# SBUF placement of the FFN's split weight and token-form buffers: group weight tiles get their own tensors at half-line offsets over the unit weight tiles

A Trainium2 kernel in raw Bass, reviewed for correctness before it was run.

## The reference

~~~python
import jax, jax.numpy as jnp
from jax import lax
import numpy as np
D_MODEL = 1024
BATCH = 1
SEQ = 512
DEPTH = 1
D_MIX = D_MODEL
D_HG = D_MIX // 2
HG_HEAD_DIM = 128
HG_HEADS = D_HG // HG_HEAD_DIM
D_RG = D_MIX - D_HG
RG_BLOCKS = 8
RG_BLOCK_DIM = D_RG // RG_BLOCKS
RG_CONV_W = 4
RG_CONV_LEFT = RG_CONV_W // 2
RG_C = 8.0
D_FF = 2816
CHUNK = 64
EPS = 1e-6
N_MOD = 9
IN_COLS = 5 * D_HG + 2 * D_RG
kernel_name = "hymba_hgrn2_rglru_macaron_adaln"
def rms_norm(x, gain):
    xf = x.astype(jnp.float32)
    y = xf * lax.rsqrt(jnp.mean(xf * xf, axis=-1, keepdims=True) + EPS)
    return (y * gain.astype(jnp.float32)).astype(x.dtype)
def modulate(h, shift, scale):
    return h * (1 + scale[:, None, :]) + shift[:, None, :]
def swiglu(h, w1, w3, w2):
    return (jax.nn.silu(h @ w1) * (h @ w3)) @ w2
def gla_chunk_scan(q, k, v, log_g):
    B, T, H, dk = q.shape
    dv = v.shape[-1]
    n = T // CHUNK
    def to_chunks(a):
        return a.astype(jnp.float32).reshape(B, n, CHUNK, H, a.shape[-1]).transpose(1, 0, 3, 2, 4)
    qc, kc, vc, gc = to_chunks(q), to_chunks(k), to_chunks(v), to_chunks(log_g)
    mask = jnp.tril(jnp.ones((CHUNK, CHUNK), dtype=bool))[:, :, None]
    def step(S, inp):
        qb, kb, vb, gb = inp
        b = jnp.cumsum(gb, axis=-2)
        b_last = b[..., -1:, :]
        o_inter = jnp.einsum('bhck,bhkv->bhcv', qb * jnp.exp(b), S)
        diff = b[..., :, None, :] - b[..., None, :, :]
        decay = jnp.exp(jnp.where(mask, diff, -jnp.inf))
        scores = jnp.einsum('bhtk,bhsk,bhtsk->bhts', qb, kb, decay)
        o = o_inter + jnp.einsum('bhts,bhsv->bhtv', scores, vb)
        S = (jnp.exp(b_last[..., 0, :])[..., None] * S
             + jnp.einsum('bhck,bhcv->bhkv', kb * jnp.exp(b_last - b), vb))
        return S, o
    S0 = jnp.zeros((B, H, dk, dv), jnp.float32)
    _, o = lax.scan(step, S0, (qc, kc, vc, gc))
    return o.transpose(1, 0, 3, 2, 4).reshape(B, T, H, dv).astype(q.dtype)
def layer_lower_bound(lb_param, layer):
    s = jax.nn.softmax(lb_param.astype(jnp.float32), axis=0)
    return (jnp.cumsum(s, axis=0) - s[0])[layer + 1]
def hgrn2_mixer(q_raw, f_fwd_raw, f_bwd_raw, i_raw, g_raw, lb_fwd, lb_bwd, norm_gain):
    B, T, _ = q_raw.shape
    split = lambda a: a.reshape(B, T, HG_HEADS, HG_HEAD_DIM)
    q = split(jax.nn.silu(q_raw))
    v = split(i_raw)
    def direction(f_raw, lb, reverse):
        f = lb + (1 - lb) * jax.nn.sigmoid(f_raw.astype(jnp.float32))
        k = split((1 - f).astype(q_raw.dtype))
        lg = split(jnp.log(f))
        if reverse:
            return gla_chunk_scan(q[:, ::-1], k[:, ::-1], v[:, ::-1], lg[:, ::-1])[:, ::-1]
        return gla_chunk_scan(q, k, v, lg)
    o = direction(f_fwd_raw, lb_fwd, False) + direction(f_bwd_raw, lb_bwd, True)
    o = rms_norm(o, norm_gain).reshape(B, T, D_HG)
    return o * jax.nn.silu(g_raw)
def centred_dwconv(x, w, b):
    y = lax.conv_general_dilated(
        x, w[:, None, :].astype(x.dtype), window_strides=(1,),
        padding=[(RG_CONV_LEFT, RG_CONV_W - 1 - RG_CONV_LEFT)],
        dimension_numbers=('NWC', 'WIO', 'NWC'), feature_group_count=x.shape[-1])
    return y + b
def rglru_direction(xc, w_a, b_a, w_x, b_x, lam, reverse):
    B, T, _ = xc.shape
    xf = xc.astype(jnp.float32)
    xb = xf.reshape(B, T, RG_BLOCKS, RG_BLOCK_DIM)
    r = jax.nn.sigmoid(jnp.einsum('btnd,nde->btne', xb, w_a.astype(jnp.float32)).reshape(B, T, D_RG)
                       + b_a.astype(jnp.float32))
    i = jax.nn.sigmoid(jnp.einsum('btnd,nde->btne', xb, w_x.astype(jnp.float32)).reshape(B, T, D_RG)
                       + b_x.astype(jnp.float32))
    log_a = -RG_C * r * jax.nn.softplus(-lam.astype(jnp.float32))
    a = jnp.exp(log_a)
    u = jnp.sqrt(-jnp.expm1(2 * log_a)) * (i * xf)
    def combine(e1, e2):
        a1, b1 = e1
        a2, b2 = e2
        return a1 * a2, a2 * b1 + b2
    _, h = lax.associative_scan(combine, (a, u), axis=1, reverse=reverse)
    return h
def rglru_mixer(rx, rgate, conv_w, conv_b,
                wa_f, ba_f, wx_f, bx_f, lam_f, wa_b, ba_b, wx_b, bx_b, lam_b):
    xc = centred_dwconv(rx, conv_w, conv_b)
    h = (rglru_direction(xc, wa_f, ba_f, wx_f, bx_f, lam_f, False)
         + rglru_direction(xc, wa_b, ba_b, wx_b, bx_b, lam_b, True))
    return h.astype(rx.dtype) * jax.nn.gelu(rgate)
def setup_inputs(seed: int = 0) -> dict:
    key = jax.random.key(seed)
    ks = jax.random.split(key, 40)
    f32 = jnp.float32
    nrm = lambda k, shape, fan_in: jax.random.normal(k, shape, f32) * (fan_in ** -0.5)
    gain = lambda k, shape: 1.0 + 0.05 * jax.random.normal(k, shape, f32)
    small = lambda k, shape: 0.01 * jax.random.normal(k, shape, f32)
    def lam_init(k):
        a_c = jax.random.uniform(k, (DEPTH, D_RG), f32, 0.9, 0.999)
        a0 = a_c ** (1.0 / RG_C)
        return jnp.log(a0) - jnp.log1p(-a0)
    return {
        "x": jax.random.normal(ks[0], (BATCH, SEQ, D_MODEL), f32),
        "c": jax.random.normal(ks[1], (BATCH, D_MODEL), f32),
        "w_ada": nrm(ks[2], (DEPTH, D_MODEL, N_MOD * D_MODEL), D_MODEL),
        "b_ada": small(ks[3], (DEPTH, N_MOD * D_MODEL)),
        "ffn1_norm": gain(ks[4], (DEPTH, D_MODEL)),
        "ffn1_w1": nrm(ks[5], (DEPTH, D_MODEL, D_FF), D_MODEL),
        "ffn1_w3": nrm(ks[6], (DEPTH, D_MODEL, D_FF), D_MODEL),
        "ffn1_w2": nrm(ks[7], (DEPTH, D_FF, D_MODEL), D_FF),
        "mix_norm": gain(ks[8], (DEPTH, D_MODEL)),
        "w_in": nrm(ks[9], (DEPTH, D_MODEL, IN_COLS), D_MODEL),
        "hg_lb_fwd": jax.random.normal(ks[10], (DEPTH + 1, D_HG), f32),
        "hg_lb_bwd": jax.random.normal(ks[11], (DEPTH + 1, D_HG), f32),
        "hg_out_norm": gain(ks[12], (DEPTH, HG_HEAD_DIM)),
        "rg_conv_w": nrm(ks[13], (DEPTH, RG_CONV_W, D_RG), RG_CONV_W),
        "rg_conv_b": small(ks[14], (DEPTH, D_RG)),
        "rg_wa_fwd": nrm(ks[15], (DEPTH, RG_BLOCKS, RG_BLOCK_DIM, RG_BLOCK_DIM), RG_BLOCK_DIM),
        "rg_ba_fwd": small(ks[16], (DEPTH, D_RG)),
        "rg_wx_fwd": nrm(ks[17], (DEPTH, RG_BLOCKS, RG_BLOCK_DIM, RG_BLOCK_DIM), RG_BLOCK_DIM),
        "rg_bx_fwd": small(ks[18], (DEPTH, D_RG)),
        "rg_lam_fwd": lam_init(ks[19]),
        "rg_wa_bwd": nrm(ks[20], (DEPTH, RG_BLOCKS, RG_BLOCK_DIM, RG_BLOCK_DIM), RG_BLOCK_DIM),
        "rg_ba_bwd": small(ks[21], (DEPTH, D_RG)),
        "rg_wx_bwd": nrm(ks[22], (DEPTH, RG_BLOCKS, RG_BLOCK_DIM, RG_BLOCK_DIM), RG_BLOCK_DIM),
        "rg_bx_bwd": small(ks[23], (DEPTH, D_RG)),
        "rg_lam_bwd": lam_init(ks[24]),
        "w_out": nrm(ks[25], (DEPTH, D_MIX, D_MODEL), D_MIX),
        "ffn2_norm": gain(ks[26], (DEPTH, D_MODEL)),
        "ffn2_w1": nrm(ks[27], (DEPTH, D_MODEL, D_FF), D_MODEL),
        "ffn2_w3": nrm(ks[28], (DEPTH, D_MODEL, D_FF), D_MODEL),
        "ffn2_w2": nrm(ks[29], (DEPTH, D_FF, D_MODEL), D_FF),
        "final_norm": gain(ks[30], (D_MODEL,)),
    }
def reference(x, c, w_ada, b_ada, ffn1_norm, ffn1_w1, ffn1_w3, ffn1_w2, mix_norm, w_in,
              hg_lb_fwd, hg_lb_bwd, hg_out_norm, rg_conv_w, rg_conv_b,
              rg_wa_fwd, rg_ba_fwd, rg_wx_fwd, rg_bx_fwd, rg_lam_fwd,
              rg_wa_bwd, rg_ba_bwd, rg_wx_bwd, rg_bx_bwd, rg_lam_bwd,
              w_out, ffn2_norm, ffn2_w1, ffn2_w3, ffn2_w2, final_norm):
    split_idx = [D_HG, 2 * D_HG, 3 * D_HG, 4 * D_HG, 5 * D_HG, 5 * D_HG + D_RG]
    for l in range(DEPTH):
        mod = jax.nn.silu(c) @ w_ada[l] + b_ada[l]
        sh1, sc1, g1, sh2, sc2, g2, sh3, sc3, g3 = jnp.split(mod, N_MOD, axis=-1)
        h = modulate(rms_norm(x, ffn1_norm[l]), sh1, sc1)
        x = x + 0.5 * g1[:, None, :] * swiglu(h, ffn1_w1[l], ffn1_w3[l], ffn1_w2[l])
        h = modulate(rms_norm(x, mix_norm[l]), sh2, sc2)
        z = h @ w_in[l]
        q_raw, f_fwd_raw, f_bwd_raw, i_raw, g_raw, rx, rgate = jnp.split(z, split_idx, axis=-1)
        o_hg = hgrn2_mixer(q_raw, f_fwd_raw, f_bwd_raw, i_raw, g_raw,
                           layer_lower_bound(hg_lb_fwd, l), layer_lower_bound(hg_lb_bwd, l),
                           hg_out_norm[l])
        o_rg = rglru_mixer(rx, rgate, rg_conv_w[l], rg_conv_b[l],
                           rg_wa_fwd[l], rg_ba_fwd[l], rg_wx_fwd[l], rg_bx_fwd[l], rg_lam_fwd[l],
                           rg_wa_bwd[l], rg_ba_bwd[l], rg_wx_bwd[l], rg_bx_bwd[l], rg_lam_bwd[l])
        y = jnp.concatenate([o_hg, o_rg], axis=-1) @ w_out[l]
        x = x + g2[:, None, :] * y
        h = modulate(rms_norm(x, ffn2_norm[l]), sh3, sc3)
        x = x + 0.5 * g3[:, None, :] * swiglu(h, ffn2_w1[l], ffn2_w3[l], ffn2_w2[l])
    return rms_norm(x, final_norm)
_drawn_inputs = setup_inputs
def setup_inputs(seed=0):
    import zlib
    import numpy as np
    out = dict(_drawn_inputs(seed))
    spreads = {}
    factors = {'ffn1_norm': 2.912,
     'hg_lb_fwd': 8.0,
     'hg_lb_bwd': 8.0,
     'hg_out_norm': 7.455,
     'rg_conv_b': 4.27,
     'rg_ba_fwd': 64.0,
     'rg_bx_fwd': 44.125,
     'rg_ba_bwd': 64.0,
     'rg_bx_bwd': 38.383,
     'ffn2_norm': 6.084}
    for name, (base, spread) in spreads.items():
        noise = np.random.default_rng([zlib.crc32(name.encode()), seed]).standard_normal(out[name].shape)
        drawn = base * np.exp(spread * noise) if base else spread * noise
        out[name] = __import__('jax').numpy.asarray(drawn.astype(out[name].dtype))
    for name, factor in factors.items():
        out[name] = (out[name] * factor).astype(out[name].dtype)
    return out
~~~

## The kernel before

This version passed the check below.

Parts that the change does not touch are left out, as marked.

~~~python
from contextlib import ExitStack
from itertools import islice
import numpy as np
import concourse.bass as bass
from concourse import mybir
F32 = mybir.dt.float32
F32R = mybir.dt.float32r
U8 = mybir.dt.uint8
ALU = mybir.AluOpType
ACT = mybir.ActivationFunctionType
P = 128
T = 512
HT = T // 2
D = 1024
FF = 2816
KD = D // P
KF = FF // P
TC = T // P
HEADS = 4
RT = 4
N_MOD = 9
EPS = 1e-6
UNIT = KD * P
HALF_LINE = 64
HALF_UNITS = KF // 2
PAIR_UNITS = HALF_UNITS - 4
LEVELS = (64, 32, 16, 8, 4, 2, 1)
PLAIN = 4
U_FFN1 = 0
U_DOWN1 = U_FFN1 + 2 * PLAIN
U_MIX = U_DOWN1 + KF
N_Z = 28
U_OUT = U_MIX + N_Z
U_FFN2 = U_OUT + 8
U_DOWN2 = U_FFN2 + 2 * PLAIN
N_UNITS = U_DOWN2 + KF
DOWN_AT = (U_DOWN1, U_DOWN2)
PAIRS = (KF - PLAIN) // 2
GROUPS = 2 * PAIRS
PRODUCTS = 7
B21, NT3, T1, NT4, T2, B12, B11 = range(PRODUCTS)
Z_UNITS = ([("v", 0), ("v", 1)] + [("rx", i) for i in range(4)] + [("v", 2), ("v", 3)]
           + [(w, 0) for w in "qfb"] + [("g", 0), ("g", 1)] + [(w, 1) for w in "qfb"] + [("g", 2), ("g", 3)]
           + [(w, 2) for w in "qfb"] + [("gate", 0), ("gate", 1)]
           + [(w, 3) for w in "qfb"] + [("gate", 2), ("gate", 3)])
EVACS = [sum(w != "v" for w, _ in Z_UNITS[:m + 1]) for m in range(len(Z_UNITS))]
TANH_MIN = -1.0 + 2.0 ** -24
OUT_BLOCKS = ([(k, o) for k in range(6) for o in range(4)] + [(k, o) for k in range(5) for o in (4, 5)]
              + [(k, o) for k in (6, 7) for o in range(4)] + [(k, o) for k in (5, 6, 7) for o in (4, 5)]
              + [(k, o) for o in (6, 7) for k in range(KD)])
Z_COLUMN = {"q": 0, "f": 512, "b": 1024, "v": 1536, "g": 2048, "rx": 2560, "gate": 3072}
BLOCKS = 4
LAST = BLOCKS - 1
COLUMNS = 32
DOWN_ROWS, MIX_ROWS = 40, 8
MODS = ("sc1", "sh1", "g1", "sh2", "sc2", "g2", "sh3", "sc3", "g3")
MOD_AT = {"sh1": 0, "sc1": 1, "g1": 2, "sh2": 3, "sc2": 4, "g2": 5, "sh3": 6, "sc3": 7, "g3": 8}
VEC = {}
_at = 0
for _name, _n in (("c", 8), ("b_ada", 72), ("norm0", 8), ("norm1", 8), ("norm2", 8), ("norm3", 8),
                  ("lb", 16), ("hg_norm", 1), ("conv_w", 16), ("conv_b", 4), ("ba", 8), ("bx", 8), ("lam", 8)):
    VEC[_name] = _at
    _at += _n
N_VEC = _at
def build(nc, xt, wu, ws, wada, c_rows, vecs_in, bd_in, consts_in, out):
    with ExitStack() as ctx:
        place = [nc.sbuf_base + (-nc.sbuf_base) % 64]
        def at(name, shape, dt, offset):
            n = int(np.prod(shape[1:])) * (1 if dt == U8 else 4)
            return nc.alloc_sbuf_tensor_at(name, shape, dt, offset=offset), offset + (n + 63) // 64 * 64
        def sb(name, shape, dt=F32):
            t, place[0] = at(name, shape, dt, place[0])
            return t
        def sem(name):
            return ctx.enter_context(nc.semaphore(name))
        x = sb("x", [P, KD, T])
        h_at = place[0]
        hhi = sb("hhi", [P, KD, T], F32R)
        hlo = sb("hlo", [P, KD, T], F32R)
        place[0] += HALF_LINE
        raw = sb("raw", [P, 2, UNIT])
        whi = sb("whi", [P, 2, UNIT], F32R)
        wlo = sb("wlo", [P, 2, UNIT], F32R)
        vecs = sb("vecs", [P, N_VEC])
        ident = sb("ident", [P, P])
        ones = sb("ones", [P, P])
        epst = sb("epst", [P, 1])
        cs32 = sb("cs32", [P, KD, COLUMNS])
        mods = sb("mods", [P, N_MOD * KD])
        scale = sb("scale", [P, 3 * KD])
        gates = sb("gates", [P, 3 * KD])
        rms = sb("rms", [P, TC])
        rinv = sb("rinv", [P, TC])
        tmp = sb("tmp", [P, 2, T])
        small = sb("small", [P, 136])
        sp4, nsp4 = small[:, 0:8], small[:, 8:16]
        lbm, omh = small[:, 16:24], small[:, 24:32]
        nomh, omk = small[:, 120:128], small[:, 128:136]
        half_b, half_gain = small[:, 56:72], small[:, 72:73]
        modt = sb("modt", [P, KD])
        arena = place[0]
        off = arena
        early, off = at("early", [P, BLOCKS, KD, T], F32, off)
        raw2, off = at("raw2", [P, 2, UNIT], F32, off)
        rows, _ = at("rows", [P, 2, T], F32, off)
        sq, _ = at("sq", [P, 4, T], F32, arena + 2 * KF * T * 4)
        outt, _ = at("outt", [P, KD, T], F32, h_at)
        off = arena
        ghi2, _ = at("ghi2", [P, KF, T], F32R, off)
        forms, off = at("forms", [P, 4, 2, KD // 2 * HT], F32R, off + PLAIN * T * 4)
        xs, off = at("xs", [P, 2, T], F32, off)
        sraw_a0, off = at("sraw_a0", [P, 4, T], F32, off)
        sraw_b0, off = at("sraw_b0", [P, T], F32, off)
        sraw_b1, off = at("sraw_b1", [P, T], F32, off)
        csr, _ = at("csr", [P, D], F32, off - 4 * D)
        ada = tuple(at(f"ada{i}", [P, D], F32, a)[0] for i, a in
                    enumerate((off - 12 * D, off - 8 * D, off, off + 4 * D)))
        hix, off = at("hix", [P, 3, T], F32R, off + HALF_LINE)
        lox, off = at("lox", [P, 3, T], F32R, off)
        sraw_a = (sraw_a0, raw[:].rearrange("p u (q n) -> p (u q) n", q=2))
        sraw_b = (sraw_b0, sraw_b1)
        g2_at = off + HALF_LINE
        g2, off = at("g2", [P, KF, T], F32, g2_at)
        glo2, _ = at("glo2", [P, KF, T], F32R, g2_at)
        h32, t_at = at("h32", [P, KD, T], F32, g2_at + PLAIN * T * 4)
        t32, _ = at("t32", [P, 4, KD // 2 * HT], F32, t_at)
        sq0, _ = at("sq0", [P, KD, T], F32, t_at)
        whi2, _ = at("whi2", [P, 2, UNIT], F32R, t_at)
        wlo2, _ = at("wlo2", [P, 2, UNIT], F32R, t_at + 2 * UNIT * 4)
        csr0, _ = at("csr0", [P, D], F32, t_at + 4 * UNIT * 4)
        c_at = off
        sq2, _ = at("sq2", [P, 4, T], F32, c_at)
        p1c, off = at("p1c", [P, 2, HT], F32, c_at)
        u2, off = at("u2", [P, HT], F32, off)
        u34, off = at("u34", [P, 2, HT], F32, off)
        csum, off = at("csum", [P, 2 * T], F32, off)
        silu2, off = at("silu2", [P, 2 * T], F32, off)
        silu_of, g32_of = silu2[:, 0:T], csum[:, 0:T]
        yhi, _ = at("yhi", [P, KD, T], F32R, h_at)
        ylo, _ = at("ylo", [P, KD, T], F32R, h_at + KD * T * 4)
        off = arena
        vn, off = at("vn", [P, TC, T], F32, off)
        pt, off = at("pt", [P, TC * TC, P], F32, off)
        w3, off = at("w3", [P, 2, 3, T], F32, off)
        cum, off = at("cum", [P, 2, 2, T], F32, off)
        dif, off = at("dif", [P, 2, 2, T], F32, off)
        dec, off = at("dec", [P, 2, 2, T], F32, off)
        qk, off = at("qk", [P, 2, 2, T], F32, off)
        lg, off = at("lg", [P, 2 * 517], F32, off)
        far, off = at("far", [P, 4, P], F32, off)
        tot, off = at("tot", [P, 2, TC], F32, off)
        etot, off = at("etot", [P, 2, 2, TC], F32, off)
        lgend, off = at("lgend", [P, TC], F32, off)
        masks, _ = at("masks", [P, 5, 32], U8, off)
        fine, _ = at("fine", [P, TC, 32], F32, off + 192)
        off += 7 * P
        resets, off = at("resets", [P, T], F32, off)
        osb, osq = tmp[:, 0, :], tmp[:, 1, :]
# ... lines 159 to 170 left out
        psum = ctx.enter_context(nc.psum_tensor("psum", [P, 8, T], F32))
# ... lines 172 to 180 left out
        def cols(hf):
            return slice(hf * HT, hf * HT + HT)
        def squares(n):
            return sq if n == 2 else sq2
        def half_sums(n, hf):
            return bank[6 + hf][:, 0:2]
        def half_rb(n, hf):
            return bank[6 + hf][:, 0:HT]
        def half_out(n, d, hf):
            return bank[(4, 5, 3, 4)[2 * hf + d - 6]][:, 0:HT]
        V_BANK = (2, 5, 3, 4)
        SQUARES_AT = (0, 8, 18, 26)
        ADDED_AT = (0, 4, 7, 11)
        USED_AT = (0, 3, 7, 10)
        ROOTS_AT = (0, 1, 3, 4)
        X_AT = (0, 0, 10, 18)
# ... lines 197 to 252 left out
        def mod(name, i=0, n=1):
            m = MODS.index(name) * KD + i
            return mods[:, m:m + n]
        SHIFT = ("sh1", "sh2", "sh3")
        STEPS = 4 + len(LEVELS)
        COARSE = (3, 4)
        W = 32
        PHASES, FINE = STEPS - 1, STEPS - 1 - COARSE[-1]
        STEPS_AT = ([[0], [1, 2]] + [[g + 1] for g in range(2, 10)],
                    [[0, 1], [2], [3, 4], [5, 6], [7], [8, 9], [10]])
        QG_COUNT = {z: 1 + sum(w in "qg" for w, _ in Z_UNITS[:m]) for m, z in enumerate(Z_UNITS) if z[0] in "qg"}
        Z_ACT_AT = ((0, 3, 5, 7, 8), (0, 3, 4, 6, 9), (0, 3, 5, 7, 9))
        Z_DVE_AT = ((2, 5, 5, 8, 10), (1, 4, 5, 8, 10), (1, 4, 5, 8, 10))
        def gate_bank(dr, ct):
            return 6 - 4 * (dr and ct % 2)
        def evac_wait(eng, h, s):
            if s <= COARSE[-1]:
                eng.wait_ge(blk_copied, 4 * h + min(s, 3) + 1)
            else:
                eng.wait_ge(blk_masked, (FINE + 1) * h + s - COARSE[-1])
        def quarter(j, s, q):
            if isinstance(j, int):
                return ws[8 * j + 4 * s + q]
            return ws[bass.ds(8 * j + (4 * s + q), 1)].rearrange("a p n -> p (a n)")
        def twice(ap):
            return ap.unsqueeze(1).broadcast_to([P, 2, T])
        def opens(j):
            return isinstance(j, int) and j % PAIRS == 0
        def pair(t, n, j):
            first = PLAIN - GROUPS * n
            if isinstance(j, int):
                return t[:, 2 * j + first:2 * j + first + 2, :].rearrange("p a t -> p (a t)")
            return t[:, bass.ds(2 * j + first, 2), :].rearrange("p a t -> p (a t)")
        def sum_bank(i, s):
            a = 4 - 4 * s
            b, half = ((a, 0), (a + 1, 0), (a + 1, 1), (a + 2, 0), (3, s), (a + 2, 1), (a, 0))[i]
            return bank[b][:, cols(half)]
        def three_banks(s):
            return psum[:, 5 - 4 * s:7 - 4 * s, :].rearrange("p b (h t) -> p (b h) t", h=2)
        hi4 = whi[:].rearrange("p u (q n) -> p (u q) n", q=2)
        lo4 = wlo[:].rearrange("p u (q n) -> p (u q) n", q=2)
        h_left, h_right = h32[:, :, 0:HT], h32[:, :, HT:T]
        def tokens(i, k):
            if i in (B21, B12, B11):
                return tuple(t[:, k + (4 if i == B21 else 0), cols(i == B12)] for t in (hhi, hlo))
            return tuple(forms[:, i - 1, p, k * HT:(k + 1) * HT] for p in range(2))
        FORM_ORDER = ((T1, 0), (NT3, 3), (T2, 1), (NT4, 2))
        def phase(h, s):
            return PHASES * h + (s if s < 4 else s - 1)
        def score_bank(h, s):
            return bank[4 + phase(h, s) % 2]
        def phase_before(h, s, n):
            p = phase(h, s) - n
            return (p // PHASES, (0, 1, 2, 4, 5, 6, 7, 8, 9, 10)[p % PHASES]) if p >= 0 else None
        def decays(h, e):
            return psum[:, 2:4, :] if 0 < h < 3 and e % 2 else dec[:, e % 2]
        block = ctx.enter_context(nc.Block())
        @block.sync
        def _(sp_):
            sp_.dma_start(vecs[:], vecs_in).then_inc(vecs_loaded, 16)
            sp_.dma_start(ident[:], consts_in[:, 0:P]).then_inc(vecs_loaded, 16)
            for i in range(4):
                n = KD // 4
                sp_.dma_start(x[:, n * i:n * i + n, :], xt[n * P * i:n * P * i + n * P].rearrange("(d p) t -> p d t", p=P)
                              ).then_inc(x_loaded[i], 16)
            for q in range(BLOCKS):
                for i in range(4):
                    n = 4 * q + i
                    sp_.dma_start(early[:, q, 2 * i:2 * i + 2, :].rearrange("p k c -> p (k c)"), wada[n]
                                  ).then_inc(first_loaded[n], 16)
                if q < 2:
                    for u in range(2):
                        sp_.dma_start((raw, raw2)[q][:, u, :], wu[2 * q + u]
                                      ).then_inc((raw_loaded, extra_loaded)[q][u], 16)
                if q == LAST - 1:
                    sp_.dma_start(csr0[:], c_rows).then_inc(c_loaded, 16)
            def unit_pair(j):
                for s in range(2):
                    sp_.wait_ge(lo_done, 2 * j + (s - 1))
                    sp_.dma_start(raw[:, s, :], wu[bass.ds(2 * j + s, 1)].rearrange("a p n -> p (a n)")
                                  ).then_inc(raw_loaded[s], 16)
            def load_group(j, s):
# ... lines 335 to 338 left out
                if not opens(j):
                    sp_.wait_ge(slo_done, 8 * j + (4 * s - 4))
                sp_.dma_start(sraw_b[s][:], quarter(j, s, 2)).then_inc(third_loaded[s], 16)
            for n in range(2):
                u_down = DOWN_AT[n]
# ... lines 344 to 356 left out
                for u in (u_down, u_down + 1):
                    sp_.dma_start(raw[:, u % 2, :], wu[u]).then_inc(raw_loaded[u % 2], 16)
            with sp_.Fori(U_DOWN2 // 2 + 1, N_UNITS // 2) as j:
                unit_pair(j)
# ... lines 361 to 366 left out
        def _(pool):
# ... lines 368 to 385 left out
            def long_sums(j, s):
                if not (opens(j) and s == 0):
                    pool.wait_ge(slo_done, 8 * j + (4 * s - 1))
                pool.wait_ge(sum_loaded[s], 16 * j + 16)
                nc.gpsimd.tensor_tensor(xs[:, 0, :], sraw_a[s][:, 2, :], sraw_a[s][:, 0, :], ALU.add).then_inc(xs_done, 1)
                pool.wait_ge(third_loaded[s], 16 * j + 16)
                pool.wait_ge(xs_done, 4 * j + (2 * s + 1))
                nc.gpsimd.tensor_tensor(xs[:, 1, :], xs[:, 0, :], sraw_b[s][:], ALU.add).then_inc(xs_done, 1)
            def up_sums(n):
                j0 = PAIRS * n
# ... lines 396 to 445 left out
        def _(act):
            def hi(j, slot):
                act.wait_ge(raw_loaded[slot], 16 if isinstance(j, int) and j == 0 else 16 * j)
                if not (isinstance(j, int) and j == 0):
                    act.wait_ge(unit_used, 2 * j + (slot - 1))
                nc.scalar.activation(whi[:, slot, :], raw[:, slot, :], ACT.Copy).then_inc(hi_done, 1)
            def hi_u(u):
                if u < N_UNITS:
# ... lines 454 to 510 left out
            def hi_second(slot):
                act.wait_ge(raw_loaded[slot], 32)
                act.wait_ge(unit_used, slot + 1)
                nc.scalar.activation(whi[:, slot, :], raw[:, slot, :], ACT.Copy).then_inc(hi_done, 1)
            def up_step(n, f, fp, i):
                j = (U_FFN1, U_FFN2)[n] // 2 + 2 * i + fp
                is_early = n == 0 and f < 2
                is_last = f == PLAIN - 1
                if is_last:
                    pass
                elif not is_early:
                    hi(j + 1, 0)
                elif f:
                    hi_second(0)
                act.wait_ge(unit_used, 2 * j + 1)
                if n or f:
                    act.wait_ge(gate_prod, f + PLAIN * n)
                nc.scalar.activation(silu_of, bank[fp], ACT.Silu).then_inc(silu_done, 1)
                if is_last:
                    group_upper(PAIRS * n, 0, 0)
                    group_upper(PAIRS * n, 0, 1)
                elif not is_early:
                    hi(j + 1, 1)
                elif f:
                    hi_second(1)
                act.wait_ge(gate_prod, f + (PLAIN * n + 1))
                nc.scalar.activation(ghi2[:, f, :], g32_of, ACT.Copy).then_inc(ghi_done, 1)
            def group_upper(j, s, part):
                if opens(j) and s == 0:
                    if part < 2:
                        act.wait_ge(unit_used, DOWN_AT[j // PAIRS] - 1 + part)
                else:
                    act.wait_ge(prod_done, 14 * j + (7 * s - (5, 3, 1, 0)[part]))
                if part == 3:
                    act.wait_ge(third_loaded[s], 16 * j + 16)
                if part < 2:
                    act.wait_ge(sum_loaded[s], 16 * j + 16)
                    src, dst = sraw_a[s][:, 2 * part:2 * part + 2, :], hi4[:, 2 * part:2 * part + 2, :]
                elif part == 2:
                    act.wait_ge(xs_done, 4 * j + (2 * s + 2))
                    src, dst = xs[:], hix[:, 0:2, :]
                else:
                    src, dst = sraw_b[s][:], hix[:, 2, :]
                nc.scalar.activation(dst, src, ACT.Copy).then_inc(shi_done, 1)
            def first_copy(j, s):
                act.wait_ge(prod_done, 14 * j + (7 * s + 1))
                if not opens(j):
                    act.wait_ge(evac_done, 8 * j + (4 * s - 7))
                nc.scalar.activation(p1c[:, s, :], sum_bank(0, s), ACT.Copy).then_inc(p1_copied, 1)
            def group_silu(j):
                act.wait_ge(prod_done, 14 * j + 7)
                if opens(j):
                    act.wait_ge(gate_prod, PLAIN * (j // PAIRS + 1))
                else:
                    act.wait_ge(g2_done, 2 * j)
                nc.scalar.activation(silu2[:, 0:HT], sum_bank(6, 0), ACT.Silu).then_inc(silu2_done, 1)
                act.wait_ge(evac_done, 8 * j + 4)
                nc.scalar.activation(silu2[:, HT:2 * T], csum[:, HT:2 * T], ACT.Silu).then_inc(silu2_done, 1)
            def g2_upper(n, i):
                j = PAIRS * n + i
                act.wait_ge(g2_done, 2 * j + 2)
                act.wait_ge(prod_done, PRODUCTS * (GROUPS * (n + 1) - 1) + min(i // 2 + 2, 5))
                nc.scalar.activation(pair(ghi2, n, j), pair(g2, n, j), ACT.Copy).then_inc(g2hi_done, 1)
            def form_upper(n, i):
                f, t = FORM_ORDER[i]
                act.wait_ge(t32_done, 4 * n + i + 1)
                nc.scalar.activation(forms[:, f - 1, 0, :], t32[:, t, :], ACT.Copy).then_inc(fhi_done, 1)
            def group_phase(j, s, last=False):
                first_copy(j, s)
                if last:
                    n = j // PAIRS
                    act.wait_ge(prod_done, PRODUCTS * (GROUPS * (n + 1) - 1) + 2)
                    hi_u(DOWN_AT[n])
                    act.wait_ge(prod_done, PRODUCTS * (GROUPS * (n + 1) - 1) + 4)
                    hi_u(DOWN_AT[n] + 1)
                    act.wait_ge(csr_loaded, 16 * (n + 1))
                    nc.scalar.activation(csr[:], csr[:], ACT.Silu).then_inc(csr_done, 1)
                    return
                for part in range(4):
                    group_upper(j + s, 1 - s, part)
                if s == 0:
                    group_silu(j)
            def ffn_up(n):
                j0 = PAIRS * n
                for f in range(PLAIN):
                    up_step(n, f, f % 2, f // 2)
                    if 0 < f < 3:
# ... lines 598 to 894 left out
        def _(dve):
            def lo(j, slot):
                dve.wait_ge(hi_done, 2 * j + (slot + 1))
                nc.vector.tensor_tensor(wlo[:, slot, :], raw[:, slot, :], whi[:, slot, :],
                                        ALU.subtract).then_inc(lo_done, 1)
            def lo_u(u):
# ... lines 901 to 969 left out
            def h_scaled(n, d, hf=0):
# ... lines 971 to 982 left out
                elif d >= 4:
                    two = [t.rearrange("p (h t) -> p h t", h=2) for t in (tmp[:, d % 2, :], x[:, d, :])]
                    nc.vector.scalar_tensor_tensor(two[0], two[1], by, psum[:, 6:8, 0:HT], ALU.mult, ALU.mult
                                                   ).then_inc(htmp_done, 1)
                else:
# ... lines 988 to 1018 left out
            def up_step(n, f, fp, i):
                j = (U_FFN1, U_FFN2)[n] // 2 + 2 * i + fp
                after_first = n or f
                is_last = f == PLAIN - 1
                if is_last:
                    group_lower(PAIRS * n, 0, 0)
                elif after_first:
                    lo(j + 1, 0)
                dve.wait_ge(unit_used, 2 * j + 2)
                dve.wait_ge(silu_done, f + (PLAIN * n + 1))
                if after_first:
                    dve.wait_ge(glo_done, f + PLAIN * n)
                nc.vector.tensor_tensor(g32_of, silu_of, bank[2 + fp], ALU.mult).then_inc(gate_prod, 1)
                if is_last:
                    group_lower(PAIRS * n, 0, 1)
                elif after_first:
                    lo(j + 1, 1)
                dve.wait_ge(ghi_done, f + (PLAIN * n + 1))
                nc.vector.tensor_tensor(glo2[:, f, :], g32_of, ghi2[:, f, :], ALU.subtract).then_inc(glo_done, 1)
            def update(n, d, src):
# ... lines 1039 to 1064 left out
                                               vec(f"norm{n}", 0, KD), ALU.add, ALU.mult).then_inc(cols_ready, 1)
            def ffn_down(n):
                branch, u0 = (0, 2)[n], DOWN_AT[n]
                rows_at = iter(range(DOWN_ROWS) if n == 0 else range(DOWN_ROWS + MIX_ROWS, 8 * (N_MOD - 2)))
                def next_rows(count):
                    for r in islice(rows_at, count):
                        ada_row(r)
                for i in range(HALF_UNITS):
                    if i < PAIRS:
                        g2_lower(n, i)
                    lo_u(u0 + 2 + i)
                    next_rows(2 if i < PAIRS else 3)
                u = u0 + HALF_UNITS
                lo_u(u + 2)
                gate_columns(branch)
                dve.wait_ge(cols_ready, (1, 5)[n])
                for d in range(4):
                    update(branch, d, bank[4 + d])
                for v in range(u + 3, u + 3 + PAIR_UNITS - 1):
                    lo_u(v)
                    next_rows(3 if v == u + 3 else 2)
                if n == 0:
                    scale_columns(1)
                update_part(branch, 6)
                update_part(branch, 7)
                for d in (4, 5):
                    lo_u(u + PAIR_UNITS + d - 2)
                    update(branch, d, bank[d - 4])
                    if d == 4:
                        next_rows(3)
                if n == 0:
                    first_turn(u + HALF_UNITS)
            def group_lower(j, s, part):
                dve.wait_ge(shi_done, 8 * j + (4 * s + part + 1))
                if part == 1:
                    dve.wait_ge(xs_done, 4 * j + (2 * s + 1))
                if part < 2:
                    src, up, dst = (t[:, 2 * part:2 * part + 2, :] for t in (sraw_a[s], hi4, lo4))
                elif part == 2:
                    src, up, dst = xs[:], hix[:, 0:2, :], lox[:, 0:2, :]
                else:
                    src, up, dst = sraw_b[s][:], hix[:, 2, :], lox[:, 2, :]
                nc.vector.tensor_tensor(dst, src, up, ALU.subtract).then_inc(slo_done, 1)
            def middle_sums(j, s):
                dve.wait_ge(prod_done, 14 * j + (7 * s + 5))
                dve.wait_ge(p1_copied, 2 * j + (s + 1))
                if not (opens(j) and s == 0):
                    dve.wait_ge(evac_done, 8 * j + 4 * s)
                nc.vector.tensor_tensor(u2[:], sum_bank(4, s), p1c[:, s, :], ALU.subtract).then_inc(evac_done, 1)
                dve.wait_ge(evac_done, 8 * j + (4 * s + 1))
                nc.vector.tensor_tensor(u34[:], three_banks(s)[:, 0:2, :],
                                        u2[:].unsqueeze(1).broadcast_to([P, 2, HT]), ALU.add).then_inc(evac_done, 1)
            def last_sums(j, s):
                dve.wait_ge(prod_done, 14 * j + (7 * s + 6))
                dve.wait_ge(evac_done, 8 * j + (4 * s + 2))
                if s:
                    dve.wait_ge(silu2_done, 2 * j + 2)
                elif opens(j):
                    dve.wait_ge(glo_done, PLAIN * (j // PAIRS + 1))
                else:
                    dve.wait_ge(g2_done, 2 * j)
                nc.vector.tensor_tensor(csum[:, T:2 * T].rearrange("p (h t) -> p h t", h=2)[:, ::-1, :],
                                        three_banks(s)[:, 1:3, :],
                                        u34[:, 0:1, :].broadcast_to([P, 2, HT]), ALU.add).then_inc(evac_done, 1)
                nc.vector.tensor_tensor(csum[:, HT:T], sum_bank(5, s), u34[:, 1, :], ALU.subtract).then_inc(evac_done, 1)
            def gated(n, j):
                out_ = pair(g2, n, j)
                dve.wait_ge(prod_done, 14 * j + 14)
                dve.wait_ge(silu2_done, 2 * j + 2)
                nc.vector.tensor_tensor(out_[:, 0:HT], silu2[:, 0:HT], sum_bank(6, 1), ALU.mult).then_inc(g2_done, 1)
                dve.wait_ge(evac_done, 8 * j + 8)
                nc.vector.tensor_tensor(out_[:, HT:2 * T], silu2[:, HT:2 * T], csum[:, HT:2 * T],
                                        ALU.mult).then_inc(g2_done, 1)
            def g2_lower(n, i):
                j = PAIRS * n + i
                dve.wait_ge(g2hi_done, j + 1)
                nc.vector.tensor_tensor(pair(glo2, n, j), pair(g2, n, j), pair(ghi2, n, j), ALU.subtract).then_inc(g2lo_done, 1)
            def token_sum(i, a, b):
                f, t = FORM_ORDER[i]
                dst = t32[:, t, :].rearrange("p (k t) -> p k t", t=HT)
                nc.vector.tensor_tensor(dst, a, b, ALU.subtract).then_inc(t32_done, 1)
            def token_form(t):
                return t32[:, t, :].rearrange("p (k t) -> p k t", t=HT)
            def form_lower(n, i):
                f, t = FORM_ORDER[i]
                dve.wait_ge(fhi_done, 4 * n + i + 1)
                nc.vector.tensor_tensor(forms[:, f - 1, 1, :], t32[:, t, :], forms[:, f - 1, 0, :], ALU.subtract
                                        ).then_inc(flo_done, 1)
            def group_phase(n, j, s, last=False):
# ... lines 1154 to 1179 left out
            def ffn_up(n):
                j0 = PAIRS * n
                for f in range(PLAIN):
                    up_step(n, f, f % 2, f // 2)
                    if f == 1 - n:
# ... lines 1185 to 1561 left out
        def _(pe):
            def three(dst, slot, col, rhi, rlo, start, stop, up=whi, low=wlo):
                a, b = up[:, slot, col:col + P], low[:, slot, col:col + P]
                nc.tensor.matmul(dst, a, rhi, start=start, stop=False)
                nc.tensor.matmul(dst, a, rlo, start=False, stop=False)
                return nc.tensor.matmul(dst, b, rhi, start=False, stop=stop)
            def up_step(n, f, fp, i):
# ... lines 1569 to 1582 left out
                for s in range(2):
                    pe.wait_ge(lo_done, 2 * j + (s + 1))
                    if not (isinstance(f, int) and f < 2) or n:
                        pe.wait_ge((silu_done, gate_prod)[s], f + (PLAIN * n - 1))
                    for k in range(KD):
                        ins = three(bank[2 * s + fp], s, k * P, hhi[:, k, :], hlo[:, k, :], k == 0, k == KD - 1)
                    ins.then_inc(unit_used, 1)
            def down_unit(n, half, slot, rhs, first, last, wait_for):
                wait_for()
                for t in range(2):
                    rhi, rlo = rhs(t)
                    for d in range(4):
                        ins = three(bank[(4, 0)[half] + d], slot, (4 * t + d) * P, rhi, rlo, first and t == 0,
                                    last and t == 1 and (half == 0 or d >= 2))
                ins.then_inc(unit_used, 1)
            def rhs_of(n, k):
                return lambda t: tuple(g[:, bass.ds(k + t, 1), :].rearrange("p a t -> p (a t)") for g in (ghi2, glo2))
            def product(j, s, i):
                first = opens(j)
                if i == 0:
                    if not first:
                        pe.wait_ge((silu2_done, g2_done)[s], 2 * j - 1)
                    elif s:
                        pe.wait_ge(gate_prod, PLAIN * (j // PAIRS + 1))
                    pe.wait_ge(slo_done, 8 * j + (4 * s + 1))
                if i == 1:
                    if not first:
                        pe.wait_ge(evac_done, 8 * j + (4 * s - 4))
                    elif s == 0:
                        pe.wait_ge(flo_done, 4 * (j // PAIRS + 1))
                if i in (2, 4, 6):
                    pe.wait_ge(slo_done, 8 * j + (4 * s + i // 2 + 1))
                if i == 4 and first and s == 0:
                    pe.wait_ge(gate_prod, PLAIN * (j // PAIRS + 1))
                elif i == 4:
                    pe.wait_ge(evac_done, 8 * j + (4 * s - 3))
                if i == 6:
                    pe.wait_ge(p1_copied, 2 * j + (s + 1))
                dst = sum_bank(i, s)
                up, low = (hi4[:, i, :], lo4[:, i, :]) if i < 4 else (hix[:, i - 4, :], lox[:, i - 4, :])
                for k in range(KD // 2):
                    a, b = up[:, k * P:(k + 1) * P], low[:, k * P:(k + 1) * P]
                    rhi, rlo = tokens(i, k)
                    nc.tensor.matmul(dst, a, rhi, start=(k == 0 and i < 6), stop=False, skip_group_check=(i == 6))
                    nc.tensor.matmul(dst, a, rlo, start=False, stop=False, skip_group_check=(i == 6))
                    ins = nc.tensor.matmul(dst, b, rhi, start=False, stop=(k == KD // 2 - 1), skip_group_check=(i == 6))
                ins.then_inc(prod_done, 1)
            def ffn_up(n):
                def both(j):
                    for s in range(2):
                        for i in range(PRODUCTS):
                            product(j, s, i)
                for f in range(2 - 2 * n, PLAIN):
                    up_step(n, f, f % 2, f // 2)
                both(PAIRS * n)
                with pe.Fori(PAIRS * n + 1, PAIRS * (n + 1)) as j:
                    both(j)
            def ffn_down(n):
                u0 = DOWN_AT[n]
                behind = PAIRS * (n + 1)
                for i in range(HALF_UNITS):
                    def wait_unit(i=i):
                        pe.wait_ge(lo_done, u0 + i + 1)
                        if i == 0:
                            pe.wait_ge(glo_done, PLAIN * (n + 1))
                            pe.wait_ge(evac_done, 8 * behind - 4)
                            pe.wait_ge(silu2_done, 2 * behind - 1)
                        if 2 * i >= PLAIN:
                            pe.wait_ge(g2lo_done, PAIRS * n + i - PLAIN // 2 + 1)
                    down_unit(n, 0, (u0 + i) % 2, rhs_of(n, 2 * i), i == 0, i == HALF_UNITS - 1, wait_unit)
                u = u0 + HALF_UNITS
                def wait_second():
                    pe.wait_ge(lo_done, u + 1)
                    pe.wait_ge(g2_done, 2 * behind)
                down_unit(n, 1, u % 2, rhs_of(n, 0), True, False, wait_second)
                with pe.Fori(0, (PAIR_UNITS - 3) // 2) as i:
                    for s in range(2):
                        v = u + 1 + s
                        def wait_in(v=v):
# ... lines 1662 to 1766 left out
            def first_unit(u, ks):
                pe.wait_ge(lo_done, u + 1)
                up, low = ((whi, wlo), (whi2, wlo2))[u // 2]
                for k in ks:
                    pe.wait_ge(hlo_done, k + 1)
                    ins = three(bank[2 * (u % 2) + u // 2], u % 2, k * P, hhi[:, k, :], hlo[:, k, :], k == 0, k == KD - 1,
                                up, low)
                if KD - 1 in ks:
                    ins.then_inc(unit_used, 1)
# ... lines 1776 to 1808 left out
            def z_half(m, part, hf=0):
# ... lines 1810 to 1813 left out
                if what == "v":
                    k = 2 * i + part
                    pe.wait_ge(hlo_done, tile_at(1, k, hf))
                    a, b = (w[:, u % 2, part * T:(part + 1) * T] for w in (whi, wlo))
                    for c in range(TC) if i >= 2 else (2 * hf, 2 * hf + 1):
                        dst, cc = bank[V_BANK[c]], slice(c * P, (c + 1) * P)
# ... lines 1820 to 1848 left out
            def scores(h, s):
# ... lines 1850 to 1857 left out
                QF, KB, KF_, QB = qk[:, 0, 0, :], qk[:, 0, 1, :], qk[:, 1, 0, :], qk[:, 1, 1, :]
# ... lines 1859 to 1984 left out
def _block_units(w, blocks):
    b = w.reshape(-1, P, KD, P).transpose(0, 2, 1, 3)
    k, o = (np.array(v) for v in zip(*blocks))
    return b[k, o].reshape(-1, 8, P, P).transpose(0, 2, 1, 3).reshape(-1, P, UNIT)
def _col_units(w):
    n = w.shape[1] // P
    return w.reshape(KD, P, n, P).transpose(2, 1, 0, 3).reshape(n, P, UNIT)
def _quarters(w):
    b = w[:, PLAIN * P:].reshape(2, KD // 2, P, PAIRS, 2, P).transpose(3, 4, 0, 2, 1, 5).reshape(PAIRS, 2, 2, P, T)
    return np.stack([b[:, 0, 1], b[:, 1, 0], b[:, 0, 0], b[:, 1, 1]], axis=1)
def _cols(v):
    return np.ascontiguousarray(v).reshape(-1, P).T
def layout(inputs):
# ... lines 1998 to 2001 left out
    def ffn(w1, w3, w2):
        units.append(np.stack([_col_units(w1)[:PLAIN], _col_units(w3)[:PLAIN]], axis=1).reshape(2 * PLAIN, P, UNIT))
        units.append(_block_units(w2, down))
    ffn(i["ffn1_w1"][0], i["ffn1_w3"][0], i["ffn1_w2"][0])
    w_in = i["w_in"][0]
    v = w_in[:, Z_COLUMN["v"]:Z_COLUMN["v"] + T].reshape(4, 2, P, T).transpose(0, 2, 1, 3).reshape(4, P, UNIT)
    z = _col_units(w_in)
    units.append(np.stack([v[t] if what == "v" else z[Z_COLUMN[what] // P + t] for what, t in Z_UNITS]))
# ... lines 2010 to 2042 left out
def kernel(**inputs):
# ... lines 2044 to 2047 left out
    aps = [nc.dram_tensor(n, a.shape, mybir.dt.from_np(a.dtype), kind="ExternalInput").ap() for n, a in arrays.items()]
    out = nc.dram_tensor("out", (D, T), F32, kind="ExternalOutput").ap()
# ... lines 2050 to 2053 left out
~~~

## The change

The change places buffers that feed the grouped FFN products at half-line (64-byte) offsets. `hi4` and `lo4` become tensors of their own, laid 64 bytes past `whi` and `wlo` in the same memory, and `forms` moves by the same step within the arena. The third long-sum tile leaves `hix` and `lox` for separate `hiy` and `loy`, each after a half-line gap. The arithmetic, the order of instructions and the semaphores stay as they were.

~~~diff
--- before.py
+++ after.py
@@ -76,12 +76,15 @@
         x = sb("x", [P, KD, T])
         h_at = place[0]
         hhi = sb("hhi", [P, KD, T], F32R)
         hlo = sb("hlo", [P, KD, T], F32R)
+        raw = sb("raw", [P, 2, UNIT])
+        hi4, _ = at("hi4", [P, 4, T], F32R, place[0] + HALF_LINE)
+        whi = sb("whi", [P, 2, UNIT], F32R)
+        place[0] += 2 * HALF_LINE
+        lo4, _ = at("lo4", [P, 4, T], F32R, place[0] + HALF_LINE)
+        wlo = sb("wlo", [P, 2, UNIT], F32R)
         place[0] += HALF_LINE
-        raw = sb("raw", [P, 2, UNIT])
-        whi = sb("whi", [P, 2, UNIT], F32R)
-        wlo = sb("wlo", [P, 2, UNIT], F32R)
         vecs = sb("vecs", [P, N_VEC])
         ident = sb("ident", [P, P])
         ones = sb("ones", [P, P])
         epst = sb("epst", [P, 1])
@@ -97,27 +100,29 @@
         lbm, omh = small[:, 16:24], small[:, 24:32]
         nomh, omk = small[:, 120:128], small[:, 128:136]
         half_b, half_gain = small[:, 56:72], small[:, 72:73]
         modt = sb("modt", [P, KD])
-        arena = place[0]
+        arena = place[0] + HALF_LINE
         off = arena
         early, off = at("early", [P, BLOCKS, KD, T], F32, off)
         raw2, off = at("raw2", [P, 2, UNIT], F32, off)
         rows, _ = at("rows", [P, 2, T], F32, off)
         sq, _ = at("sq", [P, 4, T], F32, arena + 2 * KF * T * 4)
         outt, _ = at("outt", [P, KD, T], F32, h_at)
         off = arena
         ghi2, _ = at("ghi2", [P, KF, T], F32R, off)
-        forms, off = at("forms", [P, 4, 2, KD // 2 * HT], F32R, off + PLAIN * T * 4)
+        forms, off = at("forms", [P, 4, 2, KD // 2 * HT], F32R, off + PLAIN * T * 4 + HALF_LINE)
         xs, off = at("xs", [P, 2, T], F32, off)
         sraw_a0, off = at("sraw_a0", [P, 4, T], F32, off)
         sraw_b0, off = at("sraw_b0", [P, T], F32, off)
         sraw_b1, off = at("sraw_b1", [P, T], F32, off)
         csr, _ = at("csr", [P, D], F32, off - 4 * D)
         ada = tuple(at(f"ada{i}", [P, D], F32, a)[0] for i, a in
                     enumerate((off - 12 * D, off - 8 * D, off, off + 4 * D)))
-        hix, off = at("hix", [P, 3, T], F32R, off + HALF_LINE)
-        lox, off = at("lox", [P, 3, T], F32R, off)
+        hix, off = at("hix", [P, 2, T], F32R, off + HALF_LINE)
+        hiy, off = at("hiy", [P, T], F32R, off + HALF_LINE)
+        lox, off = at("lox", [P, 2, T], F32R, off + HALF_LINE)
+        loy, off = at("loy", [P, T], F32R, off + HALF_LINE)
         sraw_a = (sraw_a0, raw[:].rearrange("p u (q n) -> p (u q) n", q=2))
         sraw_b = (sraw_b0, sraw_b1)
         g2_at = off + HALF_LINE
         g2, off = at("g2", [P, KF, T], F32, g2_at)
@@ -288,10 +293,8 @@
             b, half = ((a, 0), (a + 1, 0), (a + 1, 1), (a + 2, 0), (3, s), (a + 2, 1), (a, 0))[i]
             return bank[b][:, cols(half)]
         def three_banks(s):
             return psum[:, 5 - 4 * s:7 - 4 * s, :].rearrange("p b (h t) -> p (b h) t", h=2)
-        hi4 = whi[:].rearrange("p u (q n) -> p (u q) n", q=2)
-        lo4 = wlo[:].rearrange("p u (q n) -> p (u q) n", q=2)
         h_left, h_right = h32[:, :, 0:HT], h32[:, :, HT:T]
         def tokens(i, k):
             if i in (B21, B12, B11):
                 return tuple(t[:, k + (4 if i == B21 else 0), cols(i == B12)] for t in (hhi, hlo))
@@ -547,11 +550,11 @@
                     act.wait_ge(sum_loaded[s], 16 * j + 16)
                     src, dst = sraw_a[s][:, 2 * part:2 * part + 2, :], hi4[:, 2 * part:2 * part + 2, :]
                 elif part == 2:
                     act.wait_ge(xs_done, 4 * j + (2 * s + 2))
-                    src, dst = xs[:], hix[:, 0:2, :]
-                else:
-                    src, dst = sraw_b[s][:], hix[:, 2, :]
+                    src, dst = xs[:], hix[:]
+                else:
+                    src, dst = sraw_b[s][:], hiy[:]
                 nc.scalar.activation(dst, src, ACT.Copy).then_inc(shi_done, 1)
             def first_copy(j, s):
                 act.wait_ge(prod_done, 14 * j + (7 * s + 1))
                 if not opens(j):
@@ -1100,11 +1103,11 @@
                     dve.wait_ge(xs_done, 4 * j + (2 * s + 1))
                 if part < 2:
                     src, up, dst = (t[:, 2 * part:2 * part + 2, :] for t in (sraw_a[s], hi4, lo4))
                 elif part == 2:
-                    src, up, dst = xs[:], hix[:, 0:2, :], lox[:, 0:2, :]
-                else:
-                    src, up, dst = sraw_b[s][:], hix[:, 2, :], lox[:, 2, :]
+                    src, up, dst = xs[:], hix[:], lox[:]
+                else:
+                    src, up, dst = sraw_b[s][:], hiy[:], loy[:]
                 nc.vector.tensor_tensor(dst, src, up, ALU.subtract).then_inc(slo_done, 1)
             def middle_sums(j, s):
                 dve.wait_ge(prod_done, 14 * j + (7 * s + 5))
                 dve.wait_ge(p1_copied, 2 * j + (s + 1))
@@ -1618,9 +1621,12 @@
                     pe.wait_ge(evac_done, 8 * j + (4 * s - 3))
                 if i == 6:
                     pe.wait_ge(p1_copied, 2 * j + (s + 1))
                 dst = sum_bank(i, s)
-                up, low = (hi4[:, i, :], lo4[:, i, :]) if i < 4 else (hix[:, i - 4, :], lox[:, i - 4, :])
+                if i < 4:
+                    up, low = hi4[:, i, :], lo4[:, i, :]
+                else:
+                    up, low = (hix[:, i - 4, :], lox[:, i - 4, :]) if i < 6 else (hiy[:], loy[:])
                 for k in range(KD // 2):
                     a, b = up[:, k * P:(k + 1) * P], low[:, k * P:(k + 1) * P]
                     rhi, rlo = tokens(i, k)
                     nc.tensor.matmul(dst, a, rhi, start=(k == 0 and i < 6), stop=False, skip_group_check=(i == 6))
~~~

## The check

The check is the build for the chip, then a run in the instruction-level simulator with its race detector on. The run must end, and the outputs must be finite and agree with the reference within bounds. The ways it can end:

A. it passes
B. a data race: two accesses to the same memory (SBUF, PSUM or DRAM) that nothing orders, a PSUM bank conflict among them
C. a semaphore race: a wait that different increments can meet, or an increment or clear that is not ordered with a wait and can change what the wait sees
D. deadlock or hang: instructions wait on each other for ever, whether the build finds the cycle, the simulator stops, or the run times out
E. NaN or inf turns up in an output or on the way
F. wrong values: finite, but they differ from the reference by more than the check allows
G. a read of memory that was never written or still holds another tile's data, or an access out of bounds
H. the build refuses the kernel: no space, an operand or instruction that the hardware rules do not allow, or a check of the builder such as low-precision accumulation
I. the chip stops the program with an error

## The review, before the run

**`hi4` over `whi`: the place that deserves the least trust.** Let R be the address after `raw`.
- `whi` covers R to R+8192. Slot 0 is R..R+4096 and slot 1 is R+4096..R+8192.
- `hi4` starts at R+64. Part 0, `hi4[:, 0:2, :]`, covers R+64..R+4160. Part 1 covers R+4160..R+8256.
- Part 0 therefore covers the first 64 bytes of `whi` slot 1, which are 16 fp32r weight columns. Previously part 0 was exactly slot 0.

The entry into the groups still assumes the old match: `act.wait_ge(unit_used, DOWN_AT[j // PAIRS] - 1 + part)`.
- For n = 0, part 0 waits for `unit_used >= 7`. Units 0 to 6 are then done.
- Unit 7, the w3 unit of f = 3, sits in slot 1. At that count PE is only free to start it.
- In ACT's `up_step(0, 3, 1, 1)`, j = 3. The silu waits for `unit_used` 7, and `group_upper(PAIRS * n, 0, 0)` follows with the same count.
- Unit 7 reads `whi[:, 1, 0:128]` at k = 0. PE's next increment of `unit_used` comes only after k = 7.

The other wait in part 0 is `sum_loaded[s]`, which reports a DMA into `sraw_a0`. That buffer lies over `early`, so its load has no visible reason to follow unit 7. The ACT write and the PE read of those 16 columns are unordered.

**`lo4` over `wlo`.** The offset is the same. DVE's `group_lower(PAIRS * n, 0, 0)` waits only for `shi_done`, and it runs before `dve.wait_ge(unit_used, 2 * j + 2)`. It writes the head of `wlo` slot 1 while unit 7 may read it. FFN2 repeats both cases with `DOWN_AT[1] - 1`.

In time, silu comes first and the 16 shared columns are the last ones part 0 writes. PE may well have passed k = 0, so the numbers could survive. No semaphore guarantees it, and a race detector judges the ordering.

**The way back, groups to down units.** Safe.
- `hi_u(DOWN_AT[n])` writes slot 0, which meets only `hi4[0]` and `hi4[1]`. It waits for two products of the last group.
- Slot 1 meets `hi4[1]` to `hi4[3]` and waits for four products.

**`forms` against `ghi2`.** Safe. Pair i of `ghi2` now meets form halves i-1 and i. Forms are released in ascending order by `min(i // 2 + 2, 5)`, so the earlier half is always free. Pair 8 meets the end of the last form and `xs`. Five products of the last group cover both.

**`hix`/`hiy`, `lox`/`loy`.** Safe. Products 4 and 5 index `hix[:, i - 4, :]` and product 6 uses `hiy[:]`. ACT, DVE and PE all changed consistently. Shapes match: [P, 2, T] with `xs` and [P, T] with `sraw_b`. Increments of `shi_done` and `slo_done` are unchanged at four per group.

**Norm scratch.** `sq` stays at arena+90112 while `h32` moves by 256 bytes relative to the arena. It still meets `h32` rows 5 to 7 and `t32[0]`, as before.

**Mixer overlaps.** Doubtful. `ada0`, `ada1`, `csr` and `ada2` were exactly on `dec[0]`, `dec[1]`, `qk[0]` and `qk[1]`. Each now runs 64 bytes into the next buffer, `ada2` into `lg`. Eight ada rows are consumed during the mixer, so a release wait per tile could also be too early. The waits are not shown.

**Space.** The FFN arena ends near 210,624 bytes plus the base, 448 more than before. The Trainium skill's "SBUF — State Buffer" page gives about 208 KiB usable, which is 212,992, so the FFN part plausibly fits. The end of the mixer arena is not shown.

**Semaphore counts, dtypes, numerics.** No wait or increment was edited, and no loop trip count changed. No new deadlock or semaphore race follows. Every `hi4` row that a product reads is written first.

Chances: A 6%, B 86%, C 1%, D 1%, E 1%, F 2%, G 1%, H 2%, I 0%.

Forecast: B

## The result

The version failed with a data race.

~~~text
RaceCondition: Single-core race (core 0)
WRITE(hi4_53) without proper synchronization with prior op READ(whi_54) which is DVE instruction #94, but this WRITE is only synchronized with DVE instructions through #93.
Prior Instruction I-2298 : DVE TensorTensor wait:S[hi_done]>=8 out=[dt.float32r@wlo_56_set+1024:[[2048, 128], [1, 1024]]] in=[dt.float32@raw_52_set+1024:[[2048, 128], [1, 1024]], dt.float32r@whi_54_set+1024:[[2048, 128], [1, 1024]]] op=AluOpType.subtract  update:S[lo_done]++1
Current Instruction I-853 : ACT Activation wait:S[sum_loaded0]>=16 out=[dt.float32r@hi4_53_set:[[2048, 128], [1, 1024]]] in=[dt.float32@sraw_a0_78_set:[[2048, 128], [1, 1024]], 0, 1, 0] func=ActivationFunctionType.Copy  update:S[shi_done]++1
~~~

## The repair

A later version passed the same check. Against the failing version:

~~~diff
--- before.py
+++ after.py
@@ -16,18 +16,19 @@
 KD = D // P
 KF = FF // P
 TC = T // P
 HEADS = 4
 RT = 4
 N_MOD = 9
 EPS = 1e-6
 UNIT = KD * P
 HALF_LINE = 64
+GAP = HALF_LINE // 2
 HALF_UNITS = KF // 2
 PAIR_UNITS = HALF_UNITS - 4
 LEVELS = (64, 32, 16, 8, 4, 2, 1)
 PLAIN = 4
 U_FFN1 = 0
 U_DOWN1 = U_FFN1 + 2 * PLAIN
 U_MIX = U_DOWN1 + KF
 N_Z = 28
 U_OUT = U_MIX + N_Z
@@ -72,24 +73,26 @@
             t, place[0] = at(name, shape, dt, place[0])
             return t
         def sem(name):
             return ctx.enter_context(nc.semaphore(name))
         x = sb("x", [P, KD, T])
         h_at = place[0]
         hhi = sb("hhi", [P, KD, T], F32R)
         hlo = sb("hlo", [P, KD, T], F32R)
         raw = sb("raw", [P, 2, UNIT])
-        hi4, _ = at("hi4", [P, 4, T], F32R, place[0] + HALF_LINE)
-        whi = sb("whi", [P, 2, UNIT], F32R)
+        hi4w, _ = at("hi4", [P, 2, UNIT + GAP], F32R, place[0] + HALF_LINE)
+        whiw = sb("whi", [P, 2, UNIT + GAP], F32R)
         place[0] += 2 * HALF_LINE
-        lo4, _ = at("lo4", [P, 4, T], F32R, place[0] + HALF_LINE)
-        wlo = sb("wlo", [P, 2, UNIT], F32R)
-        place[0] += HALF_LINE
+        lo4w, _ = at("lo4", [P, 2, UNIT + GAP], F32R, place[0] + HALF_LINE)
+        wlow = sb("wlo", [P, 2, UNIT + GAP], F32R)
+        place[0] += 2 * HALF_LINE
+        whi, wlo = whiw[:, :, 0:UNIT], wlow[:, :, 0:UNIT]
+        hi4, lo4 = (w[:, :, 0:UNIT].rearrange("p u (q n) -> p u q n", q=2) for w in (hi4w, lo4w))
         vecs = sb("vecs", [P, N_VEC])
         ident = sb("ident", [P, P])
         ones = sb("ones", [P, P])
         epst = sb("epst", [P, 1])
         cs32 = sb("cs32", [P, KD, COLUMNS])
         mods = sb("mods", [P, N_MOD * KD])
         scale = sb("scale", [P, 3 * KD])
         gates = sb("gates", [P, 3 * KD])
         rms = sb("rms", [P, TC])
@@ -542,19 +545,19 @@
                 if opens(j) and s == 0:
                     if part < 2:
                         act.wait_ge(unit_used, DOWN_AT[j // PAIRS] - 1 + part)
                 else:
                     act.wait_ge(prod_done, 14 * j + (7 * s - (5, 3, 1, 0)[part]))
                 if part == 3:
                     act.wait_ge(third_loaded[s], 16 * j + 16)
                 if part < 2:
                     act.wait_ge(sum_loaded[s], 16 * j + 16)
-                    src, dst = sraw_a[s][:, 2 * part:2 * part + 2, :], hi4[:, 2 * part:2 * part + 2, :]
+                    src, dst = sraw_a[s][:, 2 * part:2 * part + 2, :], hi4[:, part]
                 elif part == 2:
                     act.wait_ge(xs_done, 4 * j + (2 * s + 2))
                     src, dst = xs[:], hix[:]
                 else:
                     src, dst = sraw_b[s][:], hiy[:]
                 nc.scalar.activation(dst, src, ACT.Copy).then_inc(shi_done, 1)
             def first_copy(j, s):
                 act.wait_ge(prod_done, 14 * j + (7 * s + 1))
                 if not opens(j):
@@ -1096,19 +1099,19 @@
                     if d == 4:
                         next_rows(3)
                 if n == 0:
                     first_turn(u + HALF_UNITS)
             def group_lower(j, s, part):
                 dve.wait_ge(shi_done, 8 * j + (4 * s + part + 1))
                 if part == 1:
                     dve.wait_ge(xs_done, 4 * j + (2 * s + 1))
                 if part < 2:
-                    src, up, dst = (t[:, 2 * part:2 * part + 2, :] for t in (sraw_a[s], hi4, lo4))
+                    src, up, dst = sraw_a[s][:, 2 * part:2 * part + 2, :], hi4[:, part], lo4[:, part]
                 elif part == 2:
                     src, up, dst = xs[:], hix[:], lox[:]
                 else:
                     src, up, dst = sraw_b[s][:], hiy[:], loy[:]
                 nc.vector.tensor_tensor(dst, src, up, ALU.subtract).then_inc(slo_done, 1)
             def middle_sums(j, s):
                 dve.wait_ge(prod_done, 14 * j + (7 * s + 5))
                 dve.wait_ge(p1_copied, 2 * j + (s + 1))
                 if not (opens(j) and s == 0):
@@ -1617,19 +1620,19 @@
                     pe.wait_ge(slo_done, 8 * j + (4 * s + i // 2 + 1))
                 if i == 4 and first and s == 0:
                     pe.wait_ge(gate_prod, PLAIN * (j // PAIRS + 1))
                 elif i == 4:
                     pe.wait_ge(evac_done, 8 * j + (4 * s - 3))
                 if i == 6:
                     pe.wait_ge(p1_copied, 2 * j + (s + 1))
                 dst = sum_bank(i, s)
                 if i < 4:
-                    up, low = hi4[:, i, :], lo4[:, i, :]
+                    up, low = hi4[:, i // 2, i % 2], lo4[:, i // 2, i % 2]
                 else:
                     up, low = (hix[:, i - 4, :], lox[:, i - 4, :]) if i < 6 else (hiy[:], loy[:])
                 for k in range(KD // 2):
                     a, b = up[:, k * P:(k + 1) * P], low[:, k * P:(k + 1) * P]
                     rhi, rlo = tokens(i, k)
                     nc.tensor.matmul(dst, a, rhi, start=(k == 0 and i < 6), stop=False, skip_group_check=(i == 6))
                     nc.tensor.matmul(dst, a, rlo, start=False, stop=False, skip_group_check=(i == 6))
                     ins = nc.tensor.matmul(dst, b, rhi, start=False, stop=(k == KD // 2 - 1), skip_group_check=(i == 6))
                 ins.then_inc(prod_done, 1)
~~~

## Which parts matter

Each of these was run through the same check:

- only the part of the repair at lines 551 to 551 (from `src, dst = sraw_a[s][:, 2 * part:2 * part + 2, :], hi4[:, 2 * part:2 *`) of the failing version: was refused by the build ("AssertionError: activation free size mismatch: AP[0] has 512 elements per partition, AP[1] has 1024 elements per partition /   line 670, in _: ffn_up(0) /   line 599, in ffn_up: up_step(n, f, f % 2, f // 2)")
- only the part of the repair at lines 1105 to 1105 (from `src, up, dst = (t[:, 2 * part:2 * part + 2, :] for t in (sraw_a[s], hi`) of the failing version: was refused by the build ("AssertionError: tensor_tensor free size mismatch: AP[0] has 512 elements per partition, AP[1] has 1024 elements per partition /   line 1271, in _: ffn_up(0) /   line 1186, in ffn_up: up_step(n, f, f % 2, f // 2)")
- only the part of the repair at lines 1626 to 1626 (from `up, low = hi4[:, i, :], lo4[:, i, :]`) of the failing version: was refused by the build ("IndexError: too many indices for AP: access pattern is 1-dimensional, but 2 were indexed /   line 1812, in _: ffn_up(0) /   line 1643, in ffn_up: both(PAIRS * n)")
- the repair without its part at lines 81 to 86 (from `hi4, _ = at("hi4", [P, 4, T], F32R, place[0] + HALF_LINE)`) of the failing version: was refused by the build ("AssertionError: activation free size mismatch: AP[0] has 512 elements per partition, AP[1] has 1024 elements per partition /   line 671, in _: ffn_up(0) /   line 600, in ffn_up: up_step(n, f, f % 2, f // 2)")
- the repair without its part at lines 551 to 551 (from `src, dst = sraw_a[s][:, 2 * part:2 * part + 2, :], hi4[:, 2 * part:2 *`) of the failing version: was refused by the build ("AssertionError: activation free size mismatch: AP[0] has 2048 elements per partition, AP[1] has 1024 elements per partition /   line 673, in _: ffn_up(0) /   line 602, in ffn_up: up_step(n, f, f % 2, f // 2)")
- the repair without its part at lines 1105 to 1105 (from `src, up, dst = (t[:, 2 * part:2 * part + 2, :] for t in (sraw_a[s], hi`) of the failing version: was refused by the build ("AssertionError: tensor_tensor free size mismatch: AP[0] has 2048 elements per partition, AP[1] has 1024 elements per partition /   line 1274, in _: ffn_up(0) /   line 1189, in ffn_up: up_step(n, f, f % 2, f // 2)")

## Why

**The fault.** These lines lay the group tiles half a line past the unit tiles:

`hi4, _ = at("hi4", [P, 4, T], F32R, place[0] + HALF_LINE)`
`whi = sb("whi", [P, 2, UNIT], F32R)`

`HALF_LINE` is 64 bytes, or 16 fp32r elements. Counted in elements of `whi`, slot 0 is 0 to 1024 and slot 1 is 1024 to 2048. Part 0, `hi4[:, 0:2, :]`, is 16 to 1040, so it meets the first 16 elements of slot 1. Before the change `hi4` was a view of `whi` and part 0 was exactly slot 0.

The waits still state the old match. For part 0 of the opening group, `act.wait_ge(unit_used, DOWN_AT[j // PAIRS] - 1 + part)` asks for 8 - 1 + 0 = 7. That covers units 0 to 6. Unit 7 lives in slot 1 and is not covered.

**How the message arises.** The prior instruction waits for `hi_done` 8 and reads `whi` at element 1024. In `lo(j, slot)` the count 2 * j + (slot + 1) = 8 gives j = 3 and slot = 1. This is `lo(3, 1)`, which makes the low half of unit 7. DVE issues it in `up_step` for n = 0, f = 2, straight after the product that raises `gate_prod` to 3.

ACT reaches `group_upper(PAIRS * n, 0, 0)` in `up_step` for f = 3. Before its silu it waits for `unit_used` 7 and for `gate_prod` 3. `unit_used` 7 reaches back through PE to `lo_done` 7, which is `lo(3, 0)`. `gate_prod` 3 reaches the third product. That fits DVE #93, and `lo(3, 1)` is the next instruction, #94. ACT waits for nothing that `lo(3, 1)` raises before it writes `hi4[:, 0:2, :]`.

By the same lines further pairs are unordered, among them PE's reads of `whi` slot 1 in unit 7 against this write, and its reads of `wlo` slot 1 against DVE's write of part 0 of `lo4`. FFN2 repeats the pattern with a wait of 74 - 1 = 73. The check stopped at the first report, so these are not run.

**The repair.** The declarations remove the fault. `GAP` is 32 elements, and both `whiw` and `hi4w` have the shape `[P, 2, UNIT + GAP]`.
- Slot 0 is 0 to 1024 and slot 1 starts at 1056.
- Part 0 is 16 to 1040, clear of slot 1.
- Part 1 is 1072 to 2096, clear of slot 0.

Part p now meets only slot p, so the unchanged counts 7 and 8 are right again. The `lo` tiles follow the same arithmetic. This is a cure: part 0 no longer overlaps slot 1, and no access is hidden from the detector.

The edits at 551, 1105 and 1626 only follow the new shape, `hi4[:, part]` and `hi4[:, i // 2, i % 2]`. Each alone was refused by the build, and the repair without the declarations, without 551 or without 1105 was refused too. Those runs show that the layout and its indices must change together. None reached the race detector, so the arithmetic, not a partial run, assigns the cure to the declarations.

**Not settled.** The second `HALF_LINE` after `wlow` has no part in this overlap by the numbers: `lo4w`'s data ends at element 2096 and `wlow` ends at 2112. No run separates it. A smaller repair would keep the failing layout and make part 0 of the opening group wait for `unit_used` 8 instead of 7. It removes these pairs by count, at the price of a later start (not run).

## On a chip

Nothing in the code stops ACT from overwriting 16 weight columns of unit 7 before DVE or PE has read them, and the Trainium skill's "Trainium Architecture — The Big Picture" calls unsynchronised access to one memory a real hazard. By instruction order the readers are probably ahead (ACT still has at least a copy and a silu to run before the write), so the numbers might come out right. No chip run is shown.

## The review in hindsight

The forecast was right and rested on the right arithmetic: "Part 0 therefore covers the first 64 bytes of `whi` slot 1", set against a wait that covers only units 0 to 6.

One reader was missed. The review named only PE as reading slot 1 under the `hi4` write. The tool reported DVE's `lo(3, 1)`, whose `raw[:, slot, :], whi[:, slot, :]` operands read the same slot. Listing every reader of `whi` would have shown it, and comparing its place in DVE's order with the `gate_prod` 3 wait shows it one instruction beyond what ACT is ordered with.

The doubt about the mixer overlaps ("Each now runs 64 bytes into the next buffer") did not bear out in the check: the repair leaves the offsets inside the arena alone and passes.

## What to carry to other kernels

When a view of a buffer becomes a tensor at a shifted address over the same memory, recompute which slot each part touches, because a wait counted for one slot need not cover a neighbouring slot that the part now also meets. Where slots lie back to back, even a shift smaller than a slot spills into the next one. Widening the slot stride by at least the shift and raising the wait to cover the neighbour are two candidates; with either, check again every overlap, the end of the last slot, and that a raised wait can still be met. For each spilled range list every engine that reads or writes it, including the one that computes a residual from it.
